# A change to a kernel

A Trainium2 kernel in raw Bass. Each change is traced through the code before it is run; then its result is given, and at the end why.

## The inputs

From the reference program:

~~~python
D_MODEL = 1024
BATCH = 1
SEQ = 128
DEPTH = 2
DEC_BATCH = 1
DEC_SEQ = 256
PAST_LEN = 128
GRID_W = 64
CHUNK = 128
Q_BLOCK = 128
EPS = 1e-6
H_SSD = 8
P_SSD = 64
D_SSD = H_SSD * P_SSD
G_SSD = 2
N_SSD = 64
CONV_W = 5
CONV_DIM = D_SSD + 2 * G_SSD * N_SSD
SSD_PROJ = D_SSD + CONV_DIM + 2 * H_SSD
H_RET = 4
DK_RET = 64
DV_RET = 64
D_RET = H_RET * DV_RET
RET_PROJ = 2 * H_RET * DK_RET + 2 * H_RET * DV_RET
H_MLA = 4
Q_RANK = 256
KV_RANK = 128
NOPE_DIM = 64
ROPE_DIM = 32
V_DIM = 64
D_MLA = H_MLA * V_DIM
MLA_PROJ = Q_RANK + KV_RANK + ROPE_DIM
ROPE_BASE = 10000.0
D_MIX = D_SSD + D_RET + D_MLA
D_IN = SSD_PROJ + RET_PROJ + MLA_PROJ
D_FF = -(-8 * D_MODEL // (3 * 256)) * 256
kernel_name = 'hybrid_ssd_retention_mla_diffusion_step'
~~~

The reference program's inputs, by name, type and shape:

~~~text
x_prompt: float32 [1, 128, 1024]
x_sample: float32 [1, 256, 1024]
c: float32 [1, 1024]
state_ssd: float32 [1, 2, 2, 8, 64, 64]
state_ret: float32 [1, 2, 2, 4, 64, 64]
cache_mla_ckv: float32 [1, 2, 128, 128]
cache_mla_krope: float32 [1, 2, 128, 32]
c_ctx: float32 [1024]
w_ada: float32 [2, 1024, 6144]
b_ada: float32 [2, 6144]
norm1_w: float32 [2, 1024]
w_in: float32 [2, 1024, 2736]
ssd_conv_w: float32 [2, 5, 768]
ssd_conv_b: float32 [2, 768]
ssd_dt_bias: float32 [2, 2, 8]
ssd_A_log: float32 [2, 2, 8]
ssd_D: float32 [2, 8]
ssd_norm_w: float32 [2, 512]
ret_decay_logit: float32 [2, 2, 4]
ret_gn_w: float32 [2, 256]
mla_q_norm_w: float32 [2, 256]
mla_w_uq: float32 [2, 256, 384]
mla_kv_norm_w: float32 [2, 128]
mla_w_ukv: float32 [2, 128, 512]
w_out: float32 [2, 1024, 1024]
norm2_w: float32 [2, 1024]
ffn_w1: float32 [2, 1024, 5632]
ffn_w2: float32 [2, 2816, 1024]
final_norm_w: float32 [1024]
~~~

## The kernel

This version passes the check below. Parts that the changes do not touch are left out, as marked.

~~~python
from contextlib import ExitStack
import numpy as np
import concourse.bass as bass
from concourse import mybir
F32 = mybir.dt.float32
F32R = mybir.dt.float32r
BF16 = mybir.dt.bfloat16
ALU = mybir.AluOpType
ACT = mybir.ActivationFunctionType
AX_X = mybir.AxisListType.X
P = 128
D = 1024
KD = D // P
DEPTH = 2
CTX, LAT = 128, 256
T = CTX + LAT
# ... lines 17 to 20 left out
RANKQ, RANKKV, ROPE, NOPE = 256, 128, 32, 64
DFF = 2816
KF = DFF // P
# ... lines 24 to 26 left out
PADT = T + 8
CONVT = T + 4
CS = (0, 132, 260)
LATC = CS[1]
BLK = KD * 2 * P
N_WIN, N_WOUT, N_F1, N_F2 = 11, 4, KF, 2 * KD
CKV_BLOCK, SIDE = 7, ROPE + 16
# ... lines 34 to 36 left out
TB = T + 2
FFN = N_WIN + N_WOUT
DOWN = FFN + N_F1
PART_TILES = 8
# ... lines 41 to 54 left out
(K_ID, K_ONE, K_EPS, K_BADA, K_FN, K_COND, K_N1, K_SUM, EARLY) = columns(P, P, 1, DEPTH * 48, KD, 2 * KD, DEPTH * KD, 2)
(K_U, K_L, K_SU, K_SL, K_BD, K_PF, K_PB, K_IP, K_IB, K_COS, K_SIN, K_PERM, K_PC, K_SEL, CONSTW) = \
    [EARLY + w for w in columns(*[P] * 9, LAT, LAT, NOPE + ROPE, 2, HS)]
U_RQ, U_RK, U_RV, U_MQ, U_CKV, U_KR, U_Z, U_G = 0, 2, 4, 6, 8, 9, 10, 14
KR0 = NOPE
CUMR = (0, 64, 96)
# ... lines 61 to 66 left out
def program(nc, x_d, const_d, small_d, win_d, wdt_d, wout_d, wf1_d, wf2_d, wada0_d, wada_d, y_d, sssd_d, sret_d, ckv_d, kr_d):
    with ExitStack() as ctx:
        def sb(name, shape, dt=F32, stack=ctx):
            return stack.enter_context(nc.sbuf_tensor(name, shape, dt))
        def sem(name):
            return ctx.enter_context(nc.semaphore(name))
# ... lines 73 to 81 left out
        x_in0 = sem("x_in0")
# ... lines 83 to 87 left out
        w_used = sem("w_used")
        dt_hi = sem("dt_hi")
        dt_split = sem("dt_split")
        kr_in = sem("kr_in")
        dt_used = sem("dt_used")
        ada0_rows = sem("ada0_rows")
        ada0_tr = sem("ada0_tr")
        mod0_ready = sem("mod0_ready")
        hn_ready = sem("hn_ready")
        sq0_ready = sem("sq0_ready")
        tap_ready = sem("tap_ready")
        sq0_pairs = sem("sq0_pairs")
        ada_used = sem("ada_used")
        ada_out = sem("ada_out")
        ada_tr = sem("ada_tr")
# ... lines 103 to 121 left out
        gsq_ready = sem("gsq_ready")
        ms_ready = sem("ms_ready")
        ln_ready = sem("ln_ready")
# ... lines 125 to 130 stand in the diff
        u_ready = sem("u_ready")
        up_raw = sem("up_raw")
        pads_zeroed = sem("pads_zeroed")
        conv_ready = sem("conv_ready")
        v_ready = sem("v_ready")
        dt_taken = sem("dt_taken")
# ... lines 137 to 206 left out
        dve_step = sem("dve_step")
# ... lines 208 to 212 left out
        h_hi, h_lo = sb("h_hi", [P, KD, TB], F32R), sb("h_lo", [P, KD, TB], F32R)
        shifted = sb("shifted", [P, 2, 2, 2])
# ... lines 215 to 223 left out
        modl = sb("modl", [P, 48, 2])
        sel = sb("sel", [P, HS], BF16)
        nv, ny, nt = (sb(n, [P, 2, T]) for n in ("nv", "ny", "nt"))
        with ExitStack() as place:
            mix_b = sb("mix_b", [P, KW2 + 2, T], F32R, place)
        upad = sb("upad", [P, 6, PADT])
        dt_stage = nt[:, 1, 0:KD * SIDE]
        ps = ctx.enter_context(nc.psum_tensor("ps", [P, 8, 512], F32))
# ... lines 232 to 234 left out
        with ExitStack() as region:
            sq = sb("sq", [P, KD, T], F32, region)
# ... lines 237 to 300 left out
        def cc(k, n=P):
            return const[:, k:k + n]
# ... lines 303 to 306 left out
        def over(ap, n):
            return ap.unsqueeze(1).to_broadcast([ap.shape[0], n, ap.shape[1]])
        ident, ones = cc(K_ID), cc(K_ONE)
        tri = (cc(K_U), cc(K_L))
        after = (cc(K_SL), cc(K_SU))
        eps = cc(K_EPS, 1)
        STATE_JOBS = ((0, 0), (0, 1), (1, 0), (2, 1))
        def slot(L, n):
            return (L * NB + n) % 2
        def win_width(n):
            return KD * P if n == CKV_BLOCK else BLK
        def bank(n):
            return 2 * ((n + 1) % 2)
        streams = ((0, 0, CTX), (1, CTX, T))
        block = ctx.enter_context(nc.Block())
        @block.sync
        def _(sp):
# ... lines 324 to 328 left out
            def load_w(L, n, src, width=BLK, i=0, per=0):
                j = slot(L, n)
                sp.wait_ge(w_split, i * per + (L * NB + n + 1))
                sp.dma_start(stage[:, j, 0:width], src).then_inc(stage_in[j], 16)
# ... lines 333 to 339 left out
            for L in range(DEPTH):
# ... lines 341 to 366 left out
                sp.wait_ge(kr_in, L + 1)
                sp.dma_start(ckv_d[L], ck[:, 0:CTX]).then_inc(stored, 16)
                sp.dma_start(kr_d[L], u[KR0:KR0 + ROPE, U_KR, 0:CTX]).then_inc(stored, 16)
# ... lines 370 to 381 left out
                for t in range(3 - 2 * L):
                    load_up(t + L * 2 + N_F1 // 2 - 4)
                    sp.wait_ge(rstd_ready, L * RSTD + 6)
# ... lines 385 to 390 left out
            for k in range(0, KD, 2):
                sp.wait_ge(y_ready, k + 2)
                sp.dma_start(y_d[:, k:k + 2, :], sq[:, k:k + 2, :]).then_inc(stored, 16)
            sp.wait_ge(stored, 16 * (4 * DEPTH + KD // 2))
        @block.tensor
        def _(pe):
            mm, tp = nc.tensor.matmul, nc.tensor.transpose
# ... lines 398 to 408 left out
            def wide_block(L, n, b, i=0, width=TB, beside=None, tiles=2):
                w_ready(L, n, i, 2)
                for s in range(tiles):
                    for k in range(KD):
                        last = split_mm(ps[:, b + s, 0:width], wtile(slot(L, n), tiles * k + s), hk(k, width), k, KD)
                        if beside and (s, k) == (1, 1):
                            beside()
                last.then_inc(w_used, 1)
# ... lines 417 to 429 left out
            def sum_squares(summed, total, squared, newest):
# ... lines 431 to 433 left out
                mm(ps[:, 7, 0:T], ones, newest, start=False, stop=True).then_inc(ms_ready, 1)
            pe.sem_inc(w_used, 2)
            pe.sem_inc(ada_used, 4)
            pe.sem_inc(ada_tr, 1)
            def dt_tile(L, k, width):
                pe.wait_ge(h_ready, L * 16 + k + 1)
                cols = slice(k * SIDE, (k + 1) * SIDE)
                last = split_mm(ps[0:SIDE, 6, 0:width], (dthi[:, cols], dtlo[:, cols]), hk(k, width), k, KD)
                if k == KD - 1:
                    last.then_inc(dt_used, 1)
            def win_tile(L, n, k, width):
                for s in range(2):
                    last = split_mm(ps[:, bank(n) + s, 0:width], wtile(slot(L, n), 2 * k + s), hk(k, width), k, KD)
                if k == KD - 1:
# ... lines 448 to 455 stand in the diff
            pe.wait_ge(zeroed, 2)
            idle_products(8)
            pe.wait_ge(const_in, 16)
            for k in range(KD // 2):
                pe.wait_ge(sq0_pairs, k + 1)
                last = mm(ps[:, 7, 0:T], ones, sq[:, k, :], start=(k == 0), stop=(k == KD // 2 - 1))
            last.then_inc(ms_ready, 1)
            pe.wait_ge(cond_ready, 1)
            def ada0_chunk(m):
# ... lines 465 to 468 left out
                for k in range(KD):
                    j = k % 4
                    last = mm(ps[j * CW:(j + 1) * CW, 4, half], cond[:, k, :], ada0[m][:, k, :], start=(k < 4), stop=(k >= 4))
                    if k == 3:
                        last.then_inc(ada_used, 1)
# ... lines 474 to 483 stand in the diff
            def turn_dt(L):
                pe.wait_ge(dt_taken, L + 1)
                for c in range(NCH):
                    last = tp(ps[:, 5, c * 16:c * 16 + 16], nt[ROPE:SIDE, 0, c * P:c * P + P],
                              const[ROPE:SIDE, K_ID + ROPE:K_ID + SIDE])
                last.then_inc(dt_tr, 1)
            for m in range(2):
                ada0_chunk(m)
                idle_products(1)
                ada0_sum(m)
                idle_products(1)
# ... lines 495 to 517 stand in the diff
                    w_ready(L, 0)
                    for k in range(KD):
                        dt_tile(L, k, TB)
                        win_tile(L, 0, k, TB)
                        if k == 4:
                            sum_squares(L * 12, ny[:, 1, :], L * 16, nv[:, 1, :])
# ... lines 524 to 531 left out
                pe.wait_ge(kr_in, L + 1)
# ... lines 533 to 550 left out
                def turn_values(c, bank):
                    for t in range(4):
                        last = tp(ps[:, bank, t * P:t * P + P], v[:, t, CS[c]:CS[c] + P], ident)
                    last.then_inc(tr_ps, 1)
# ... lines 555 to 561 stand in the diff
                pe.wait_ge(v_ready, L * 6 + 6)
                for c in range(NCH):
                    last = tp(ps[:, 5, P + c * P:P + c * P + P], v[:, 4, CS[c]:CS[c] + P], ident)
                last.then_inc(tr_ps, 1)
                pe.wait_ge(tr_ready, L * 4 + 3)
                ada_turn(L * TURNS + 1, bank=7)
                pe.wait_ge(tr_ready, L * 4 + 4)
                for s, (c, d) in enumerate(STATE_JOBS):
                    pe.wait_ge(vte_ready, L * 4 + s + 1)
                    for g in range(2):
                        last = mm(ps[d * 64:d * 64 + 64, 6 - s // 2 * 2, g * 256:g * 256 + 256],
                                  bt[:, c, g * 64:g * 64 + 64], vte[s][:, g * 256:g * 256 + 256], start=True, stop=True)
# ... lines 574 to 580 stand in the diff
                        last = mm(ps[:, 3, t0:t1], ones, part_sq, start=True, stop=True)
                    last.then_inc(ms_ready, 1)
                pe.wait_ge(cumt_ready, L * 2 + 2)
                pe.wait_ge(sel_ready, 1)
                pe.wait_ge(mod_ready, L * TURNS + 3)
                for c in range(NCH):
                    for g in range(2):
# ... lines 588 to 606 left out
                        if q == 5:
# ... lines 608 to 610 left out
                            pe.wait_ge(u_ready, L * N_WIN + 6)
# ... lines 612 to 683 left out
                pe.wait_ge(u_ready, L * N_WIN + N_WIN)
# ... lines 685 to 712 left out
                for hp in range(2):
                    c0 = C_UKV + hp * 128
                    mm(ps[:, 2 + hp, 0:512], small[:, c0:c0 + 128], ck[:, 0:512], start=True, stop=True).then_inc(k_ps, 1)
# ... lines 716 to 721 left out
                pe.wait_ge(rstd_ready, L * RSTD + 4)
# ... lines 723 to 739 left out
                def wout_tile(half, m, b):
# ... lines 741 to 745 left out
                    last.then_inc(w_used if m % 4 == 3 else wo_ps, 1)
                def wout_part(m, k0, k1):
# ... lines 748 to 750 left out
                    if k1 == KW2:
                        last.then_inc(w_used if m % 4 == 3 else wo_ps, 1)
# ... lines 753 to 815 left out
                for k in range(KD):
                    pe.wait_ge(h_ready, L * 16 + KD + k + 1)
# ... lines 818 to 821 left out
                last.then_inc(w_used, 1)
# ... lines 823 to 841 left out
                def ffn_down(i, m, first=False):
                    pe.wait_ge(x_ready, L * 24 + i * 2 + (2 * KD + m))
                    for j in range(2):
# ... lines 845 to 850 left out
                        last.then_inc(w_used, 1)
# ... lines 852 to 859 left out
        def _(act):
            f = nc.scalar.activation
            def split_hi(L, n, width=BLK, i=0, per=0):
                g = L * NB + n
                act.wait_ge(w_used, i * per + (g + 1))
                act.wait_ge(stage_in[g % 2], i * (8 * per) + 16 * (g // 2 + 1))
                f(whi[:, g % 2, 0:width], stage[:, g % 2, 0:width], ACT.Copy).then_inc(w_hi, 1)
            def split_dt(L):
                act.wait_ge(dt_in, L * 16 + 16)
                act.wait_ge(dt_used, L)
                f(dthi[:], dt_stage, ACT.Copy).then_inc(dt_hi, 1)
            def rstd(val, src, width, inv):
                act.wait_ge(ms_ready, val)
                act.wait_ge(rstd_ready, val)
                y = ny[:, 0:width, :]
                f(y, src, ACT.Ln, bias=eps, scale=inv).then_inc(ln_ready, 1)
                act.wait_ge(ln_ready, val)
                f(y, y, ACT.Exp, scale=-0.5).then_inc(y0_ready, 1)
            def square(k):
                f(sq[:, k, :], x[:, k, :], ACT.Square).then_inc(sq_ready, 1)
            def shifts_high(b):
                f(h_hi[:, :, T:TB], modl[:, b:b + KD, :], ACT.Copy).then_inc(shift_hi, 1)
            def scaled_high(k, a):
                for st, t0, t1 in streams:
                    last = f(h_hi[:, k, t0:t1], x[:, k, t0:t1], ACT.Copy, scale=modl[:, a + k, st:st + 1])
                last.then_inc(h_hi_ready, 1)
            def ffn_tile(L, i, j, width):
# ... lines 887 to 893 left out
                f(hid_hi[:, bass.ds(i * 2 + j, 1), :], (ny, nt)[j][:, 1:2, :], ACT.Copy).then_inc(hid_hi_ready, 1)
            def mix_high(L, k, src):
                if k < 6:
                    act.wait_ge(mix_src, L * 6 + k + 1)
                f(mix_t[k][0], src, ACT.Copy).then_inc(mix_hi, 1)
            def use_exp_and_ln():
                nc.scalar.preload_act_table_set("natural_log_exp_and_others")
            act.dma_start(x[:, 0:KD // 2, :], x_d[:, 0:KD // 2, :]).then_inc(x_in0, 16)
# ... lines 902 to 909 left out
            f(cond[:, :, 0:2], cc(K_COND, 2 * KD).rearrange("p (k s) -> p k s", s=2), ACT.Silu).then_inc(cond_ready, 1)
            act.wait_ge(x_in1, 16)
            for k in range(KD // 2, KD):
                f(sq[:, k, :], x[:, k, :], ACT.Square).then_inc(sq0_ready, 1)
            use_exp_and_ln()
            split_hi(0, 0)
# ... lines 916 to 923 stand in the diff
                if L:
                    rstd(L * RSTD + 1, ps[:, 7:8, 0:T], 1, 1.0 / D)
                def silu_channels(t):
                    act.wait_ge(conv_ready, L * 6 + t + 1)
                    f(v[:, t, :], v[:, t, :], ACT.Silu, bias=sc(C_CB + t)).then_inc(v_ready, 1)
                def split_next(n):
# ... lines 930 to 955 stand in the diff
                                o = (2, LATC + 2 - CTX)[st]
                                dst = upad[:, 2 * n + a, t0 + o:t1 + o]
                            else:
# ... lines 959 to 988 stand in the diff
                f(cum[:].rearrange("p d c h -> p (d c h)"), ps[:, 5, 0:48], ACT.Copy).then_inc(cum_ready, 1)
                f(tedt[:].rearrange("p d c h -> p (d c h)"), ps[:, 5, 48:96], ACT.Exp).then_inc(cum_ready, 1)
                f(cd[:], ps[:, 5, 96:96 + HS], ACT.Exp).then_inc(cum_ready, 1)
                act.wait_ge(cumt_ps, L + 1)
                f(cumt[:], cum_rows, ACT.Copy).then_inc(cumt_hi, 1)
                win_out(2)
                split_next(2)
# ... lines 996 to 1010 stand in the diff
                f(xt[:, 2, :], ps[:, 0, :], ACT.Copy).then_inc(tr_ready, 1)
                act.wait_ge(tr_ps, L * 4 + 4)
                f(bt[:].rearrange("p c n -> p (c n)"), ps[:, 5, P:P + T], ACT.Copy).then_inc(tr_ready, 1)
                use_exp_and_ln()
                act.wait_ge(v_ready, L * 6 + 6)
                for g in range(2):
                    rows = slice(g * 64, g * 64 + 64)
                    for half in range(2):
                        f(cstack[half * 64:half * 64 + 64, g, :], v[rows, 5, CS[1]:CS[1] + LAT], ACT.Copy).then_inc(cc_ready, 1)
                for c in range(NCH):
                    for g in range(2):
# ... lines 1022 to 1033 left out
                        if q == 3:
                            act.wait_ge(u_ready, L * N_WIN + 8)
# ... lines 1036 to 1038 left out
                            for part_sq, t0, t1 in lat_sq:
                                f(part_sq, u[:, U_CKV, t0:t1], ACT.Square).then_inc(gsq_ready, 1)
                        if q == 4:
                            act.wait_ge(ms_ready, L * RSTD + 2)
                            act.wait_ge(rstd_ready, L * RSTD + 2)
# ... lines 1044 to 1047 left out
                        if q == 5:
                            for cr in range(NCH - 1):
                                act.wait_ge(kv_ps, L * 3 + cr + 1)
                                f(kvt[:, cr, :], ps[:, 5 + cr, :], ACT.Copy).then_inc(kv_ready, 1)
# ... lines 1052 to 1054 left out
                            f(kvt[:, NCH - 1, :], ps[:, 5 + NCH - 1, :], ACT.Copy).then_inc(kv_ready, 1)
# ... lines 1056 to 1068 left out
                act.wait_ge(u_ready, L * N_WIN + N_WIN - 1)
                f(u[:, U_Z:U_Z + 4, :], u[:, U_Z:U_Z + 4, :], ACT.Silu).then_inc(gates_ready, 1)
                def take_query(h):
                    act.wait_ge(q_ps, L * HM + h + 1)
                    f(qh[0:96, h, :], ps[0:96, h % 2, 0:T], ACT.Copy).then_inc(q_taken, 1)
                take_query(0)
                take_query(1)
                act.wait_ge(u_ready, L * N_WIN + N_WIN)
# ... lines 1077 to 1079 left out
                f(ck[:, P:2 * P], sc(C_CKV, P), ACT.Copy).then_inc(ck_ready, 1)
                act.wait_ge(kr_in, L + 1)
                f(kr[rrow, 0:CTX], u[rrow, U_KR, 0:CTX], ACT.Copy).then_inc(kr_ready, 1)
                f(kr[rrow, CTX:2 * P], small[rrow, C_KR:C_KR + P], ACT.Copy).then_inc(kr_ready, 1)
                act.wait_ge(ssd_gated, L * 2 + 2)
                act.wait_ge(w_used, L * NB + N_WIN + 2)
# ... lines 1086 to 1092 left out
                for h in range(HM):
                    act.wait_ge(k_ps, L * 2 + h // 2 + 1)
                    f(kh[0:64, h, :], ps[h % 2 * 64:h % 2 * 64 + 64, 2 + h // 2, 0:512], ACT.Copy).then_inc(k_ready, 1)
                for kt in range(4):
                    act.wait_ge(vm_ps, L * 4 + kt + 1)
                    f(vm[:, kt, :], ps[:, 2 if kt % 2 else 7, 0:256], ACT.Copy).then_inc(vm_ready, 1)
                act.wait_ge(centred, L + 1)
                f(ry2[:], ry[:], ACT.Square).then_inc(gsq_ready, 1)
                act.wait_ge(w_used, L * NB + N_WIN + 2)
# ... lines 1102 to 1104 left out
                for i in range(NATT + 2):
# ... lines 1106 to 1112 left out
                    if i >= 2:
# ... lines 1114 to 1118 left out
                        f(pt[:, a % 4 // 2, a % 2, 0:nk * P], ps[:, 2 + a % 2, 0:nk * P], ACT.Copy).then_inc(pt_ready, 1)
# ... lines 1120 to 1146 left out
                def down_square(t):
# ... lines 1148 to 1152 left out
                    f(nv[:, t % 2, :], x[:, t, :], ACT.Square).then_inc(sq_ready, 1)
                use_exp_and_ln()
                if L + 1 < DEPTH:
                    act.wait_ge(fact1, 2)
                    act.wait_ge(w_used, L * NB + DOWN + 2)
# ... lines 1158 to 1169 left out
        def _(dve):
            steps = [0]
            tt, ts, stt = nc.vector.tensor_tensor, nc.vector.tensor_scalar, nc.vector.scalar_tensor_tensor
            def step(ins):
                steps[0] += 1
                ins.then_inc(dve_step, 1)
                dve.wait_ge(dve_step, steps[0])
            def split_lo(L, n, width=BLK, i=0, per=0):
                g = L * NB + n
                dve.wait_ge(w_hi, i * per + (g + 1))
                tt(wlo[:, g % 2, 0:width], stage[:, g % 2, 0:width], whi[:, g % 2, 0:width].bitcast(F32), ALU.subtract)\
                    .then_inc(w_split, 1)
            def split_dt(L):
                dve.wait_ge(dt_hi, L + 1)
                tt(dtlo[:], dt_stage, dthi[:].bitcast(F32), ALU.subtract).then_inc(dt_split, 1)
# ... lines 1185 to 1187 left out
            def ada_mod(turn, p, w=1, bank=4):
                dve.wait_ge(ada_tr, turn + 1)
                for half in range(w):
                    for st in range(2):
                        t0 = (p + half) * PART_TILES
# ... lines 1193 to 1197 left out
            def rstd(val, src, width, inv):
                n, y, t = nv[:, 0:width, :], ny[:, 0:width, :], nt[:, 0:width, :]
                dve.wait_ge(ln_ready, val)
                ts(n, src, -0.5 * inv, -0.5 * EPS, ALU.mult, ALU.add)
                dve.wait_ge(y0_ready, val)
                step(tt(t, y, y, ALU.mult))
                step(tt(t, t, n, ALU.mult))
                stt(n, t, 1.5, y, ALU.add, ALU.mult).then_inc(rstd_ready, 1)
                dve.wait_ge(rstd_ready, val + 1)
            def shifts_low(b, n):
                dve.wait_ge(shift_hi, n)
                tt(h_lo[:, :, T:TB], modl[:, b:b + KD, :], h_hi[:, :, T:TB].bitcast(F32), ALU.subtract)
            def scaled_low(n, k, a):
                dve.wait_ge(h_hi_ready, n)
                for st, t0, t1 in streams:
                    last = stt(h_lo[:, k, t0:t1], x[:, k, t0:t1], modl[:, a + k, st:st + 1], h_hi[:, k, t0:t1].bitcast(F32),
                               ALU.mult, ALU.subtract)
                last.then_inc(h_ready, 1)
            def shifted_from(p, b, tiles=2):
                nc.vector.tensor_copy(shifted[:, p, 0:tiles], ps[:, b:b + tiles, T:TB])
            def mix_low(L, k, src):
                dve.wait_ge(mix_hi, L * KD + k + 1)
                tt(mix_t[k][1], src, mix_t[k][0].bitcast(F32), ALU.subtract).then_inc(mix_ready, 1)
# ... lines 1221 to 1226 left out
            def wout_residual(L, half, m, bank):
                if m % 4 == 3:
                    dve.wait_ge(w_used, L * NB + N_WIN + 2 * half + m // 4 + 3)
# ... lines 1230 to 1232 left out
            def mixer_gates(L):
                dve.wait_ge(mod_ready, L * TURNS + 3)
                nc.vector.tensor_copy(modl[:, 16:24, :], mod[:, base(L, 16), :]).then_inc(gate1_ready, 1)
# ... lines 1236 to 1239 left out
            nc.vector.memset(upad[:], 0.0).then_inc(zeroed, 1)
# ... lines 1241 to 1244 left out
            dve.sem_inc(rstd_ready, 1)
            dve.sem_inc(w_split, 2)
            dve.sem_inc(up_raw, 2)
            dve.wait_ge(x_in0, 16)
            for k in range(KD // 2):
                last = tt(sq[:, k, :], x[:, k, :], x[:, k, :], ALU.mult)
            step(last)
            for k in range(KD // 2):
                dve.wait_ge(sq0_ready, k + 1)
                tt(sq[:, k, :], sq[:, k, :], sq[:, k + KD // 2, :], ALU.add).then_inc(sq0_pairs, 1)
            def ada0_taken(m):
# ... lines 1256 to 1290 stand in the diff
            nc.vector.tensor_copy(sel[:], cc(K_SEL, HS)).then_inc(sel_ready, 1)
            for L in range(DEPTH):
                if L:
                    split_lo(L, 1)
                    rstd(L * RSTD + 1, ps[:, 7:8, 0:T], 1, 1.0 / D)
                def evac(n):
                    dve.wait_ge(w_used, L * NB + n + 3)
                    if n >= 2:
                        dve.wait_ge(u_ready, L * N_WIN + n - 1)
                    b = bank(n)
                    shifted_from(n % 2, b, 1 if n == CKV_BLOCK else 2)
                    if n < 3:
                        tt(upad[:, 2 * n:2 * n + 2, 2:2 + CTX], ps[:, b:b + 2, 0:CTX], over(nv[:, 0, 0:CTX], 2), ALU.mult)
                        last = tt(upad[:, 2 * n:2 * n + 2, LATC + 2:LATC + 2 + LAT], ps[:, b:b + 2, CTX:T],
                                  over(nv[:, 0, CTX:T], 2), ALU.mult)
                    elif n == CKV_BLOCK:
                        last = tt(u[:, U_CKV, :], ps[:, b, 0:T], nv[:, 0, :], ALU.mult)
                    else:
                        last = tt(u[:, 2 * n - 6:2 * n - 4, :], ps[:, b:b + 2, 0:T], over(nv[:, 0, :], 2), ALU.mult)
                    last.then_inc(u_raw, 1)
                def conv_pair(t):
                    dve.wait_ge(tap_ready, L * 6 + t + 2)
                    for w in range(1, CONVW):
                        for a in (t, t + 1):
                            ins = stt(v[:, a, :], upad[:, a, w:w + CONVT], sc(C_CW + w * 6 + a), v[:, a, :], ALU.mult, ALU.add)
                            if w == CONVW - 1:
                                ins.then_inc(conv_ready, 1)
                            elif a == t + 1:
                                step(ins)
                def dt_biased():
                    dve.wait_ge(dt_tr, L + 1)
                    dve.wait_ge(small_in, L * 16 + 16)
                    ts(spx[:, 48:60], sc(C_LGB, 12), -1.0, None, ALU.mult)
                    step(tt(spx[:, 0:48].rearrange("p (c n) -> p c n", c=NCH),
                            ps[:, 5, 0:48].rearrange("p (c n) -> p c n", c=NCH), over(sc(C_DTB, 16), NCH), ALU.add))
                    stt(spp[:], spx[:], -1.0, spx[:], ALU.mult, ALU.max).then_inc(abs_ready, 1)
                def step_sizes():
                    dve.wait_ge(exps_ready, L * 2 + 2)
                    step(ts(spq[:], sps[:], 2.0, None, ALU.add))
                    step(nc.vector.reciprocal(spq[:], spq[:]))
                    step(tt(sps[:], sps[:], spq[:], ALU.mult))
                    step(tt(spq[:], sps[:], sps[:], ALU.mult))
                    step(ts(spp[:], spq[:], 1.0 / 15, None, ALU.mult))
                    for odd in (13, 11, 9, 7, 5, 3):
                        step(stt(spp[:], spp[:], 1.0 / odd, spq[:], ALU.add, ALU.mult))
                    ts(spx[:], spx[:], 0.0, None, ALU.max)
                    step(stt(spp[:], spp[:], 1.0, sps[:], ALU.add, ALU.mult))
                    step(stt(dts[:], spp[:], 2.0, spx[:], ALU.mult, ALU.add))
                    nc.vector.memset(loga_wide[:, 48:80], 0.0)
                    stt(loga.rearrange("p c d h -> p c (d h)"), dts[:, 0:48].rearrange("p (c n) -> p c n", c=NCH), -1.0,
# ... lines 1341 to 1361 stand in the diff
                    dve.wait_ge(dt_taken, L + 1)
                    evac(1)
                    dt_biased()
# ... lines 1365 to 1372 stand in the diff
                dve.wait_ge(cumt_rest, L + 1)
                low = slice(CUMR[1], P)
                nc.vector.tensor_copy(cumt[low, :], rest[low]).then_inc(cumt_ready, 1)
                dve.wait_ge(cumt_ready, L * 2 + 1)
                low = slice(CUMR[2], P)
# ... lines 1378 to 1385 stand in the diff
                       ALU.mult).then_inc(tedt_ready, 1)
                split_lo(L, 5)
                ada_rows(L * 6 + 2)
                h8 = "p (h n) -> p h n"
                dve.wait_ge(h0_copied, L + 1)
                for d, half in enumerate(halves):
                    tt(enter[1 - d][half].rearrange(h8, h=HS), small[half, C_H0S:C_H0S + 512].rearrange(h8, h=HS),
                       cd[half].unsqueeze(2).to_broadcast([64, HS, 64]), ALU.mult).then_inc(hs_decayed, 1)
# ... lines 1394 to 1398 left out
                for d, half in enumerate(halves):
                    tt(enter[1 - d][half], enter[1 - d][half], ps[half, 4, :], ALU.add).then_inc(ssd_state, 1)
# ... lines 1401 to 1406 left out
                for c in range(NCH):
                    for g in range(2):
                        q = 2 * c + g
                        dve.wait_ge(score_ps, L * 6 + q + 1)
                        if q >= 2:
                            dve.wait_ge(amat_ready, L * 6 + q - 1)
                        for d in range(2):
# ... lines 1414 to 1421 stand in the diff
                        if c:
                            dve.wait_ge(ec_ready, L * 8 + 2 * (q - 1))
                        for hh in range(HSG):
                            h = g * HSG + hh
                            last = ts(ew[:, q % 2, hh, :], ps[:, 5, hh * P:hh * P + P], cum[:, 0, c, h:h + 1], None, ALU.subtract)
                        step(last)
# ... lines 1428 to 1444 left out
                        if q == 5:
# ... lines 1446 to 1451 left out
                            stt(ny[:], nt[:], 1.5, ny[:], ALU.add, ALU.mult).then_inc(rstd_ready, 1)
                            dve.wait_ge(rstd_ready, L * RSTD + 3)
                            for m in range(2):
                                uq = u[:, U_MQ + m, :]
                                stt(uq, uq, sc(C_QN + m), ny[:, 0, :], ALU.mult, ALU.mult).then_inc(qn_ready, 1)
                        if q == 1:
                            dve.wait_ge(rexp_ready, L + 1)
                            for d in range(2):
                                for o in range(2):
                                    last = stt(rmt[d][:, o], rmt[d][:, o], 0.125, over(tri[d], 2), ALU.mult, ALU.mult)
                            step(last)
                            tt(rm, rmt[0], rmt[1], ALU.add).then_inc(rmat_ready, 1)
                            ts(ter[:], ter[:], 0.125, None, ALU.mult).then_inc(rmat_ready, 1)
                            fwd, bwd = halves
                            nc.vector.tensor_copy(late_r[bwd, :], enter_r[0][bwd])
                            step(tt(late_r[fwd, :].rearrange(h8, h=HR), enter_r[0][fwd].rearrange(h8, h=HR),
# ... lines 1468 to 1475 stand in the diff
                    dve.wait_ge(rst_ps, L * 4 + s + 1)
                    half = halves[d]
                    if s < 2:
                        last = nc.vector.tensor_copy(rout[half, :], ps[half, 5 + s % 2, 0:256])
                    else:
                        last = tt(enter_r[1 - d][half], enter_r[1 - d][half], ps[half, 5 + s % 2, 0:256], ALU.add)
# ... lines 1482 to 1495 left out
                for c0, t0, t1 in ((0, 0, CTX), (LATC, CTX, T)):
                    z = u[:, U_Z:U_Z + 4, t0:t1]
                    tt(z, z, v[:, 0:4, c0:c0 + t1 - t0], ALU.mult).then_inc(ssd_gated, 1)
# ... lines 1499 to 1506 left out
                dve.wait_ge(kr_in, L + 1)
                step(tt(kr[rrow, 256:512], u[rrow, U_KR, CTX:T], cos, ALU.mult))
                tt(kr[rrow, 256:512], kr[rrow, 256:512], rt[rrow, 0, :], ALU.add).then_inc(kr_ready, 1)
# ... lines 1510 to 1516 left out
                for hp in range(2):
# ... lines 1518 to 1524 left out
                    tt(q, q, rt[rrow], ALU.add).then_inc(q_ready, 1)
                dve.wait_ge(ry_ps, L * 3 + 3)
                nc.vector.tensor_copy(ry[:], ps[:, 0:2, 0:T]).then_inc(ry_taken, 1)
                for m in range(4):
                    z = u[:, U_Z + m, :]
                    stt(z, z, sc(C_SN + m), nv[:, 0, :], ALU.mult, ALU.mult).then_inc(mix_src, 1)
                dve.wait_ge(mu_ps, L + 1)
                dve.wait_ge(ry_taken, L + 1)
                tt(ry[:], ry[:], ps[:, 0:2, 0:T], ALU.subtract).then_inc(centred, 1)
# ... lines 1534 to 1538 left out
                for i in range(NATT + 1):
                    if i in (5, 6):
                        m = i - 5
                        dve.wait_ge(rstd_ready, L * RSTD + 5)
# ... lines 1543 to 1547 left out
                    if i < NATT:
# ... lines 1549 to 1551 left out
                        ts(att[:, 1, i:i + 1], att[:, 0, i:i + 1], -SCALE, None, ALU.mult).then_inc(max_ready, 1)
                    if i >= 1:
# ... lines 1554 to 1558 left out
                        ts(w, w, att[:, 3, a:a + 1], None, ALU.mult).then_inc(p_ready, 1)
                    if i == 1:
                        ada_mod(L * TURNS + 2, L * 6 + 3, 2)
                        dve.wait_ge(ln_ready, L * RSTD + 4)
                        ts(nv[:], ps[:, 5:7, 0:T], -0.5, -0.5 * EPS, ALU.mult, ALU.add).then_inc(halved, 1)
                    if i == 2:
                        dve.wait_ge(y0_ready, L * RSTD + 4)
                        tt(nt[:], ny[:], ny[:], ALU.mult).then_inc(root_step, 1)
                    if i == 3:
                        dve.wait_ge(root_step, L * 2 + 1)
                        dve.wait_ge(halved, L * 2 + 2)
                        tt(nt[:], nt[:], nv[:], ALU.mult).then_inc(root_step, 1)
                    if i == 4:
                        dve.wait_ge(root_step, L * 2 + 2)
                        stt(nv[:], nt[:], 1.5, ny[:], ALU.add, ALU.mult).then_inc(rstd_ready, 1)
# ... lines 1574 to 1580 left out
                split_lo(L, N_WIN + 3)
                dve.wait_ge(mod_ready, L * TURNS + 4)
                nc.vector.tensor_copy(modl[:, 24:32, :], mod[:, base(L, 24), :]).then_inc(fact2, 1)
                stt(modl[:, 32:40, :], mod[:, base(L, 32), :], 1.0, spread(sc(C_N2, KD), 2, [P, KD]), ALU.add,
                    ALU.mult).then_inc(fact2, 1)
# ... lines 1586 to 1592 stand in the diff
                        split_lo(L, FFN)
                scaled_low(L * 16 + 2 * KD, KD - 1, 32)
                split_lo(L, FFN + 1)
                rstd(L * RSTD + 5, ps[:, 7:8, 0:T], 1, 1.0 / D)
                def ffn_tile(i, j, width):
                    t = (ny, nt)[j]
                    dve.wait_ge(w_used, L * NB + i * 2 + (FFN + j + 3))
                    shifted_from(j, 2 * j)
                    tt(t[:], ps[:, 2 * j:2 * j + 2, 0:T], over(nv[:, 0, :], 2), ALU.mult).then_inc(up_raw, 1)
# ... lines 1602 to 1620 left out
                nc.vector.tensor_copy(modl[:, 40:48, :], mod[:, base(L, 40), :]).then_inc(gate2_ready, 1)
                dve.wait_ge(gate2_ready, L + 1)
                if L + 1 < DEPTH:
                    dve.wait_ge(mod_ready, (L + 1) * TURNS + 2)
                    nc.vector.tensor_copy(modl[:, 0:8, :], mod[:, base(L + 1, 0), :]).then_inc(fact1, 1)
                    stt(modl[:, 8:16, :], mod[:, base(L + 1, 8), :], 1.0, spread(cc(K_N1 + (L + 1) * KD, KD), 2, [P, KD]),
                        ALU.add, ALU.mult).then_inc(fact1, 1)
                for j in range(2):
                    ffn_tile(N_F1 // 2 - 1, j, F2BLK)
                for t in range(KD):
                    for j in range(2):
                        if t < KD - 1:
                            split_lo(L, DOWN + 2 * t + j + 2, F2BLK)
                    if t == KD - 1 and L + 1 < DEPTH:
                        split_dt(L + 1)
                        split_lo(L + 1, 0)
                    dve.wait_ge(w_used, L * NB + DOWN + 2 * t + 1 + 3)
                    residual(L, t % 2, t, 40)
# ... lines 1639 to 1645 stand in the diff
                stt(sq[:, k, :], x[:, k, :], cc(K_FN + k, 1), nv[:, 0, :], ALU.mult, ALU.mult).then_inc(y_ready, 1)
        @block.gpsimd
        def _(pool):
            g = nc.gpsimd
            dtv = dts[:, 0:48].rearrange("p (c d h) -> p c d h", c=NCH, d=2)
            for L in range(DEPTH):
# ... lines 1652 to 1660 left out
                pool.wait_ge(kr_in, L + 1)
                back = nt[:].rearrange("p a t -> p (a t)")[:, 0:HSG * P].rearrange("p (h i) -> p h i", h=HSG)
                for c in range(NCH):
                    for gr in range(2):
# ... lines 1665 to 1675 left out
                        g.tensor_tensor(amat[:, q % 2], amat[:, q % 2], back, ALU.add).then_inc(amat_ready, 1)
# ... lines 1677 to 1694 left out
                for k in range(1, KD - 1):
# ... lines 1696 to 1698 left out
                    g.tensor_tensor(sq[:, 0, :], sq[:, 0, :], sq[:, k, :], ALU.add).then_inc(sq_summed, 1)
                if L + 1 < DEPTH:
                    pool.wait_ge(w_used, L * NB + FFN + 2)
                    g.memset(upad[:], 0.0).then_inc(pads_zeroed, 1)
# ... lines 1703 to 1747 left out
def kernel(x_prompt, x_sample, c, state_ssd, state_ret, cache_mla_ckv, cache_mla_krope, c_ctx, w_ada, b_ada, norm1_w,
# ... lines 1749 to 1755 left out
    def tiles(a):
# ... lines 1757 to 1794 left out
        arr(mla_w_ukv).reshape(n, P, HM, 2, 64).transpose(0, 1, 3, 2, 4).reshape(n, P, 512)], axis=2)
# ... lines 1796 to 1817 left out
~~~

## The check

Each version is built for the chip and then run in the instruction-level simulator with its race detector on. The run must end, and the outputs must be finite and agree with the reference within bounds. A version can fail by a data race, a semaphore race, a deadlock, NaN or inf, wrong values, a read of memory that it has not written, or a refusal by the build. The simulator fills memory that was never written with NaN and refuses most reads of bytes that still belong to an earlier tile. The race detector takes semaphore waits and drains, with what follows from them, as order. Queue order serves between TensorE's matmuls and transposes, except in the row-tile case below; on another engine it does not order a compute instruction's write after an earlier compute instruction's read, whatever the distance. It also counts as data races, when nothing orders them, two engines on one PSUM bank and 32-partition quadrant, reads included; two matmuls from different row tiles of one tiling mode into one bank and quadrant; and two Pool instructions in which different Q7 cores both read or both write the same 16 partitions, the cores being counted from each operand's start partition. A wait on an engine's compute instruction covers its earlier compute instructions. Most reads of SBUF or PSUM bytes last written under another tensor's name are refused, padding included.

## Change 1, to the kernel above

~~~diff
--- before.py
+++ after.py
@@ -125,6 +125,7 @@
         y0_ready = sem("y0_ready")
         rstd_ready = sem("rstd_ready")
         shift_hi = sem("shift_hi")
+        fact0 = sem("fact0")
         h_hi_ready = sem("h_hi_ready")
         h_ready = sem("h_ready")
         u_raw = sem("u_raw")
@@ -448,8 +449,8 @@
                     last.then_inc(w_used, 1)
             def win_block(L, n, beside=None):
                 if n >= 2:
-                    pe.wait_ge(u_raw if L else u_ready, n - 1)
-                wide_block(L, n, bank(n), width=TB if L else T, beside=beside, tiles=1 if n == CKV_BLOCK else 2)
+                    pe.wait_ge(u_raw, L * N_WIN + n - 1)
+                wide_block(L, n, bank(n), beside=beside, tiles=1 if n == CKV_BLOCK else 2)
             def idle_products(n):
                 for _ in range(n):
                     mm(ps[:, 2, 0:T], upad[:, 0, 0:P], upad[:, 1, 0:T], start=True, stop=True)
@@ -474,10 +475,8 @@
                 last.then_inc(ada_used, 1)
             def ada0_sum(m):
                 pe.wait_ge(ada0_rows, m + 1)
-                if m == 1:
-                    pe.wait_ge(rstd_ready, 2)
                 for p in range(2):
-                    last = mm(ps[:, 5 + m % 2 * 2, 4 * m + 2 * p:4 * m + 2 * p + 2],
+                    last = mm(ps[:, 5, 4 * m + 2 * p:4 * m + 2 * p + 2],
                               adac[:, m % 2 * 256 + p * P:m % 2 * 256 + p * P + P],
                               const[:, K_SUM:K_SUM + 2], start=True, stop=True)
                 last.then_inc(ada0_tr, 1)
@@ -495,23 +494,21 @@
             for m in range(KD):
                 if m + 2 < KD:
                     ada0_chunk(m + 2)
-                if m == 0:
-                    idle_products(2)
                 if m >= 5:
                     if m == 5:
                         w_ready(0, 1)
-                    win_tile(0, 1, m - 5, T)
-                if m + 2 < KD:
-                    ada0_sum(m + 2)
+                    win_tile(0, 1, m - 5, TB)
                 if m == 0:
                     pe.wait_ge(dt_split, 1)
                     w_ready(0, 0)
-                dt_tile(0, m, T)
-                win_tile(0, 0, m, T)
-            win_tile(0, 1, 3, T)
+                dt_tile(0, m, TB)
+                win_tile(0, 0, m, TB)
+                if m + 2 < KD:
+                    ada0_sum(m + 2)
+            win_tile(0, 1, 3, TB)
             turn_dt(0)
             for k in range(4, KD):
-                win_tile(0, 1, k, T)
+                win_tile(0, 1, k, TB)
             for L in range(DEPTH):
                 if L:
                     pe.wait_ge(dt_split, L + 1)
@@ -555,7 +552,7 @@
                 turn_values(0, 6)
                 turn_values(1, 7)
                 win_block(L, 4)
-                pe.wait_ge(u_raw if L else u_ready, 4)
+                pe.wait_ge(u_raw, L * N_WIN + 4)
                 turn_values(2, 0)
                 for k in range(4, KD):
                     ada_block(L * 6 + 2, k)
@@ -574,7 +571,7 @@
                     last.then_inc(st_ps, 1)
                 def query_sums():
                     pe.wait_ge(gsq_ready, L * 4 + 2)
-                    pe.wait_ge(u_raw if L else u_ready, 9)
+                    pe.wait_ge(u_raw, L * N_WIN + 9)
                     for m in range(2):
                         mm(ps[:, 2, 0:T], ones, q_sq[m], start=(m == 0), stop=(m == 1))
                     for part_sq, t0, t1 in lat_sq:
@@ -916,8 +913,9 @@
             rstd(1, ps[:, 7:8, 0:T], 1, 1.0 / D)
             split_dt(0)
             for m in range(KD):
-                act.wait_ge(hn_ready, m + 1)
-                f(h_hi[:, m, 0:T], sq[:, m, :], ACT.Copy).then_inc(h_hi_ready, 1)
+                act.wait_ge(fact0, m + 1)
+                f(h_hi[:, m, T:TB], modl[:, m, :], ACT.Copy).then_inc(shift_hi, 1)
+                scaled_high(m, 8)
                 if m == 2:
                     split_hi(0, 1)
             for L in range(DEPTH):
@@ -930,26 +928,10 @@
                     if n < N_WIN - 1:
                         split_hi(L, n + 2, win_width(n + 2))
                 def take_rotary_keys():
-                    if L:
-                        act.wait_ge(dt_taken, L + 1)
-                        src = nt[0:ROPE, 0, :]
-                    else:
-                        act.wait_ge(dt_used, 1)
-                        src = ps[0:ROPE, 6, 0:T]
-                    f(u[KR0:KR0 + ROPE, U_KR, :], src, ACT.Copy).then_inc(kr_in, 1)
-                def copy_out(n):
-                    act.wait_ge(w_used, n + 3)
-                    b = bank(n)
-                    if n < 3:
-                        f(upad[:, 2 * n:2 * n + 2, 2:2 + CTX], ps[:, b:b + 2, 0:CTX], ACT.Copy)
-                        last = f(upad[:, 2 * n:2 * n + 2, LATC + 2:LATC + 2 + LAT], ps[:, b:b + 2, CTX:T], ACT.Copy)
-                    elif n == CKV_BLOCK:
-                        last = f(u[:, U_CKV, :], ps[:, b, 0:T], ACT.Copy)
-                    else:
-                        last = f(u[:, 2 * n - 6:2 * n - 4, :], ps[:, b:b + 2, 0:T], ACT.Copy)
-                    last.then_inc(u_ready, 1)
-                def add_shift(n):
-                    act.wait_ge(u_raw, n + 1)
+                    act.wait_ge(dt_taken, L + 1)
+                    f(u[KR0:KR0 + ROPE, U_KR, :], nt[0:ROPE, 0, :], ACT.Copy).then_inc(kr_in, 1)
+                def win_out(n):
+                    act.wait_ge(u_raw, L * N_WIN + n + 1)
                     for a in range(1 if n == CKV_BLOCK else 2):
                         for st, t0, t1 in streams:
                             if n < 3:
@@ -959,30 +941,19 @@
                                 dst = u[:, 2 * n - 6 + a, t0:t1]
                             last = f(dst, dst, ACT.Identity, bias=shifted[:, n % 2, a, st:st + 1])
                     last.then_inc(u_ready, 1)
-                def win_out(n):
-                    (add_shift if L else copy_out)(n)
                 def first_taps(t):
                     act.wait_ge(u_ready, L * N_WIN + t // 2 + 1)
                     for a in (t, t + 1):
                         f(v[:, a, :], upad[:, a, 0:CONVT], ACT.Copy, scale=sc(C_CW + a)).then_inc(tap_ready, 1)
-                if L == 0:
-                    take_rotary_keys()
                 act.wait_ge(small_in, L * 16 + 16)
-                if L == 0:
-                    win_out(0)
-                    split_next(0)
-                else:
-                    split_next(0)
-                    win_out(0)
-                    first_taps(0)
-                    split_next(1)
-                    take_rotary_keys()
+                split_next(0)
+                win_out(0)
+                first_taps(0)
+                split_next(1)
+                take_rotary_keys()
                 f(expa[:], sc(C_ALOG, 16), ACT.Exp).then_inc(exps_ready, 1)
                 act.wait_ge(abs_ready, L + 1)
                 f(sps[:], spp[:], ACT.Exp, scale=-1.0).then_inc(exps_ready, 1)
-                if L == 0:
-                    first_taps(0)
-                    split_next(1)
                 win_out(1)
                 first_taps(2)
                 act.wait_ge(cum_ps, L + 1)
@@ -996,15 +967,11 @@
                 for t in range(4):
                     silu_channels(t)
                 first_taps(4)
-                if L == 0:
-                    win_out(3)
-                    split_next(3)
                 for c in range(2):
                     act.wait_ge(tr_ps, L * 4 + c + 1)
                     f(xt[:, c, :], ps[:, 6 + c, :], ACT.Copy).then_inc(tr_ready, 1)
-                if L:
-                    win_out(3)
-                    split_next(3)
+                win_out(3)
+                split_next(3)
                 for t in range(4, 6):
                     silu_channels(t)
                 act.wait_ge(tr_ps, L * 4 + 3)
@@ -1256,35 +1223,29 @@
                 half = slice(m % 2 * 256, m % 2 * 256 + 256)
                 dve.wait_ge(ada_used, 4 + 2 * m + 2)
                 nc.vector.tensor_copy(adac[:, half], ps[:, 4, half]).then_inc(ada0_rows, 1)
-            def normed(m):
-                tt(sq[:, m, :], x[:, m, :], nv[:, 0, :], ALU.mult)
             def modulated(m):
                 dve.wait_ge(ada0_tr, m + 1)
-                step(tt(modl[:, bass.ds(m, 2, step=8), :],
-                        ps[:, 5 + m % 2 * 2, 4 * m:4 * m + 4].rearrange("p (a s) -> p a s", a=2),
+                step(tt(modl[:, bass.ds(m, 2, step=8), :], ps[:, 5, 4 * m:4 * m + 4].rearrange("p (a s) -> p a s", a=2),
                         const[:, bass.ds(K_BADA + m, 2, step=8)].unsqueeze(2).to_broadcast([P, 2, 2]), ALU.add))
-                step(stt(modl[:, 8 + m, :], modl[:, 8 + m, :], 1.0, cc(K_N1 + m, 1).to_broadcast([P, 2]), ALU.add, ALU.mult))
-                for st, t0, t1 in streams:
-                    last = ts(sq[:, m, t0:t1], sq[:, m, t0:t1], modl[:, 8 + m, st:st + 1], modl[:, m, st:st + 1],
-                              ALU.mult, ALU.add)
-                last.then_inc(hn_ready, 1)
-            def normed_low(m):
-                dve.wait_ge(h_hi_ready, m + 1)
-                tt(h_lo[:, m, 0:T], sq[:, m, :], h_hi[:, m, 0:T].bitcast(F32), ALU.subtract).then_inc(h_ready, 1)
+                stt(modl[:, 8 + m, :], modl[:, 8 + m, :], 1.0, cc(K_N1 + m, 1).to_broadcast([P, 2]), ALU.add, ALU.mult)\
+                    .then_inc(fact0, 1)
+                dve.wait_ge(fact0, m + 1)
+            def low(m):
+                dve.wait_ge(shift_hi, m + 1)
+                tt(h_lo[:, m, T:TB], modl[:, m, :], h_hi[:, m, T:TB].bitcast(F32), ALU.subtract)
+                scaled_low(m + 1, m, 8)
+            ada0_taken(0)
             split_lo(0, 0)
-            ada0_taken(0)
-            rstd(1, ps[:, 7:8, 0:T], 1, 1.0 / D)
             ada0_taken(1)
-            normed(0)
             for m in range(KD):
                 modulated(m)
                 if m == 0:
                     split_dt(0)
+                low(m)
+                if m == 1:
+                    rstd(1, ps[:, 7:8, 0:T], 1, 1.0 / D)
                 if m == 3:
                     split_lo(0, 1)
-                if m < KD - 1:
-                    normed(m + 1)
-                normed_low(m)
                 if m + 2 < KD:
                     ada0_taken(m + 2)
             dve.wait_ge(rest_in, 16)
@@ -1341,21 +1302,15 @@
                         over(expa[:], NCH), ALU.mult, ALU.mult).then_inc(loga_ready, 1)
                     ts(lg[:], dts[:, 48:60], -1.0, None, ALU.mult).then_inc(loga_ready, 1)
                 dve.wait_ge(dt_used, L + 1)
-                if L == 0:
-                    nc.vector.tensor_copy(nt[ROPE:SIDE, 0, :], ps[ROPE:SIDE, 6, 0:T]).then_inc(dt_taken, 1)
-                    dt_biased()
-                    split_lo(L, 2)
-                    step_sizes()
-                    split_lo(L, 3)
-                    conv_pair(0)
-                else:
+                if True:
                     side = slice(0, SIDE)
                     nc.vector.tensor_copy(shifted[side, 1, 0, :], ps[side, 6, T:TB])
                     step(tt(nt[side, 0, :], ps[side, 6, 0:T], nv[side, 0, :], ALU.mult))
                     for st, t0, t1 in streams:
                         last = ts(nt[side, 0, t0:t1], nt[side, 0, t0:t1], shifted[side, 1, 0, st:st + 1], None, ALU.add)
                     last.then_inc(dt_taken, 1)
-                    dve.wait_ge(pads_zeroed, L)
+                    if L:
+                        dve.wait_ge(pads_zeroed, L)
                     evac(0)
                     split_lo(L, 2)
                     conv_pair(0)
@@ -1365,8 +1320,7 @@
                     split_lo(L, 3)
                     step_sizes()
                 conv_pair(2)
-                if L:
-                    evac(2)
+                evac(2)
                 dve.wait_ge(cumt_hi, L + 1)
                 rest = ny[:].rearrange("p a t -> p (a t)")
                 tt(rest, cum_rows, cumt[:], ALU.subtract).then_inc(cumt_rest, 1)
@@ -1378,8 +1332,7 @@
                 tt(cumt[low, :], rest[low], cumt[low, :], ALU.subtract).then_inc(cumt_ready, 1)
                 split_lo(L, 4)
                 conv_pair(4)
-                if L:
-                    evac(3)
+                evac(3)
                 dve.wait_ge(cum_ready, L * 3 + 3)
                 for d in range(2):
                     tt(tedt[:, d], tedt[:, d], dts[:, 0:48].rearrange("p (c d h) -> p d c h", c=NCH, d=2)[:, d],
@@ -1414,8 +1367,7 @@
                             tt(stm[:, d, g, :], ps[:, 7, 0:P], tri[d], ALU.mult).then_inc(stm_ready, 1)
                         if c and g == 0:
                             skip(c - 1)
-                        if L:
-                            evac(4 + q)
+                        evac(4 + q)
                         dve.wait_ge(row_ps, L * 6 + q + 1)
                         if q >= 2:
                             dve.wait_ge(y_ps, L * 6 + q - 1)
@@ -1468,8 +1420,7 @@
                                        cdr[fwd].unsqueeze(2).to_broadcast([64, HR, 64]), ALU.mult))
                             step(tt(enter_r[0][bwd].rearrange(h8, h=HR), enter_r[0][bwd].rearrange(h8, h=HR),
                                        cdr[bwd].unsqueeze(2).to_broadcast([64, HR, 64]), ALU.mult))
-                if L:
-                    evac(10)
+                evac(10)
                 skip(NCH - 1)
                 def ret_end(s):
                     c, d = STATE_JOBS[s]
@@ -1586,7 +1537,7 @@
                 for m in range(KD):
                     wout_residual(L, 1, m, SECOND[m % 4])
                     if m == 0:
-                        shifts_low(24, 2 * L + 1)
+                        shifts_low(24, KD + 2 * L + 1)
                     else:
                         scaled_low(L * 16 + KD + m, m - 1, 32)
                     if m == 5:
@@ -1639,7 +1590,7 @@
                     if L + 1 < DEPTH:
                         if t == 0:
                             dve.wait_ge(fact1, 2)
-                            shifts_low(0, 2 * L + 2)
+                            shifts_low(0, KD + 2 * L + 2)
                         scaled_low((L + 1) * 16 + t + 1, t, 8)
             rstd(RSTD * DEPTH + 1, ps[:, 7:8, 0:T], 1, 1.0 / D)
             for k in range(KD):
~~~

### Trace

1. The diff, hunk by hunk.
 - New semaphore `fact0`.
 - `win_block`: the waits become `u_raw, L * N_WIN + n - 1`, and the width becomes TB.
 - `ada0_sum`: every output goes to PSUM bank 5 (it was `5 + m % 2 * 2`, banks 5 and 7), and the `rstd_ready, 2` wait is gone.
 - PE layer 0 loop: width TB, `ada0_sum(m + 2)` moves after `dt_tile`/`win_tile`, and two idle products go.
 - `turn_values` and `query_sums` wait on `u_raw` in both layers.
 - ACT: the h_hi loop waits on `fact0`, writes h_hi columns T:TB, then calls `scaled_high(m, 8)`.
 - ACT: `copy_out` goes, `win_out` is the shift add in both layers, and the order of blocks is unified.
 - DVE: `normed`/`normed_low` go; `modulated` reads bank 5 only; `low(m)` writes h_lo; `rstd(1, ...)` moves after `low(1)`.
 - DVE: `evac(n)` runs in layer 0 too, through the side/`shifted` path, and the `shifts_low` counts gain KD.

2. `fact0` and `shift_hi` counts. `modulated(m)` increments `fact0` once, so it stands at m + 1 afterwards. ACT waits `fact0, m + 1`, then increments `shift_hi` to m + 1 and `h_hi_ready` to m + 1. DVE `low(m)` waits `shift_hi, m + 1`, and `scaled_low(m + 1, m, 8)` waits `h_hi_ready, m + 1`. After eight trips `shift_hi` is 8. In layer 0 the later waits are `KD + 2L + 1` = 9 and `KD + 2L + 2` = 10, one increment for each `shifts_high` call. The counts agree.

3. Are the modl bytes ready for ACT? The first op in `modulated` is stepped. It writes modl columns m and 8 + m. The second rewrites column 8 + m and increments `fact0`. A wait on that instruction covers the earlier one, and `dve.wait_ge(fact0, m + 1)` guards the DVE's own reads. Closed.

4. Does the start-up order hang? ACT `rstd(1)` waits `ms_ready` and `rstd_ready` 1 (preset by `sem_inc(rstd_ready, 1)`) and its own `ln_ready`. It needs nothing from DVE's later `rstd`. PE trip m = 0: chunk(2), then `dt_split` 1, which DVE gives after `modulated(0)`. Then `dt_tile(0, 0)` waits `h_ready` 1 from `low(0)`, and then `ada0_sum(2)` waits `ada0_rows` 3 from `ada0_taken(2)`. DVE `ada0_taken(2)` waits `ada_used` 4 + 4 + 2 = 10, which chunk(2) at the head of the PE trip supplies. No cycle appears in the printed lines. Trip m = 5 issues no `low`-dependent wait ahead of its source: `win_tile(0, 1, 0, TB)` reads h tile 0, which is complete.

5. Bank 5 in `ada0_sum` and `modulated`. The write is `mm(ps[:, 5, 4 * m + 2 * p:...], ...)`, with `last.then_inc(ada0_tr, 1)`. The read is `ps[:, 5, 4 * m:4 * m + 4]` after `dve.wait_ge(ada0_tr, m + 1)`. The columns of different m are disjoint, but the bank and all four quadrants are the same. Can sum(m + 1) on PE run while `modulated(m)` reads?
 - Before the loop, DVE issues `ada0_taken(0)`, `split_lo(0, 0)`, `ada0_taken(1)`; the loop starts with `modulated(0)`.
 - PE issues chunk(0), idle, sum(0), idle, chunk(1), idle, sum(1).
 - sum(1) waits only `ada0_rows, 2`. `ada0_taken(1)` gives that increment, and it stands ahead of `modulated(0)` in the DVE order.
 - `modulated(0)` waits only `ada0_tr, 1`, which sum(0) supplied.
 - So after `ada0_rows` = 2, PE writes bank 5 columns 4:8 while DVE reads bank 5 columns 0:4. Neither waits for the other.

6. Does another wait close it indirectly? For sum(1) before `modulated(0)`, DVE would need `ada0_tr` 2; it asks for 1. For sum(1) after it, PE would need an increment made after the read, such as `fact0`, `h_ready`, `dt_split` or `ada0_rows` 3. The first PE wait of that kind is `pe.wait_ge(dt_split, 1)`, which comes after sum(1). The body of `ada0_chunk` is partly left out, but chunk(1) cannot wait on anything after `modulated(0)`: `ada0_taken(1)` itself waits on chunk(1)'s `ada_used` 8, and it stands ahead of `modulated(0)`. The pair stays open.

7. A middle trip. PE at m = 2: `dt_tile(0, 2, TB)` waits `h_ready` 3, then sum(4) waits `ada0_rows` 5, given by `ada0_taken(4)` at the end of DVE trip 2. The next DVE op is `modulated(3)`. It waits `ada0_tr` 4, which sum(3) already gave in PE trip 1, and reads bank 5. sum(4) writes bank 5 at the same point. The same gap is open. The last pair is sum(7) in PE trip 5 against `modulated(6)`. It repeats in every trip.

8. Did the older layout have this gap? With `5 + m % 2 * 2`, sum(m + 1) used the other bank. sum(m + 2), which shares the bank, waits `ada0_rows` m + 3, given after `modulated(m)`. So the alternation supplied the separation. The PSUM page of the Trainium skill says that a TensorE write and a VectorE read in the same bank and quadrant collide even at disjoint columns, and the check counts that as a race.

9. Bank 7. The removed `rstd_ready, 2` wait protected the sum(1) write to bank 7 from the `rstd` reads. With all sums in bank 5, nothing printed in the start-up phase writes bank 7 after the sum of squares. Closed.

10. Layer 0 evacuation. `evac(0)` waits `w_used` 3 (preset 2 plus block 0), reads bank 2 and writes `upad`, which was zeroed by the DVE memset. It reads `nv[:, 0, :]`, which `rstd(1)` has written and waited on. `dt_stage` lies in nt half 1, while `rstd` with width 1 uses nt half 0. PE `win_block(0, 2)` waits `u_raw` 1, from `evac(0)`. ACT `win_out(0)` waits `u_raw` 1, and `shifted` is filled by DVE before that increment. Columns T:TB of banks and h tiles are written by `low` and the ACT line before `h_ready`. These close.

11. The name `low`. The function is called before the DVE layer loop, and `low = slice(...)` rebinds it only inside that loop. All calls precede the rebinding, so the build does not trip.

12. Weighing. The fault met first is the unordered pair on PSUM bank 5: PE `ada0_sum(1)` against the DVE read in `modulated(0)`. Both are released by `ada0_taken(1)` with no edge between them, and the pair recurs for each m up to 6. No hang, semaphore ambiguity or build fault was found ahead of it. The forecast is a data race, in the form of a PSUM bank conflict.

Verdict before the run: it fails with a data race (chance of passing: 4 in 100).

### Result

The version failed with a data race.

~~~text
PsumBankConflict: PSUM bank conflict (core 0): PE WRITE(ps) and the earlier DVE READ(ps) both use PSUM bank 5, partitions 0-31, and nothing orders them: the earlier instruction is DVE instruction #14 and engine PE is only synchronized with DVE instructions through #13.
Prior Instruction I-6275 : DVE TensorTensor wait:S[ada0_tr]>=1 out=[dt.float32@modl_set:[[96, 128], [16, 2], [1, 2]]] in=[dt.float32@ps_set+2560:[[4096, 128], [1, 4]], dt.float32@const_set+257:[[2165, 128], [8, 2], [0, 2]]] op=AluOpType.add  update:S[dve_step]++1
Current Instruction I-500 :  PE Matmult wait:S[ada0_rows]>=2 out=[dt.float32@ps_set+2564:[[4096, 128], [1, 2]]] in=[dt.float32@const_set+393:[[2165, 128], [1, 2]], dt.float32@adac_set+256:[[512, 128], [1, 128]]] start_tensor_calc=True stop_tensor_calc=True tile_size=(128, 128) tile_position=(0, 0) 
~~~

## Trying a fix

Step 5 found it: the PE write waiting `ada0_rows` >= 2 is `ada0_sum(1)`, and DVE instruction #14, waiting `ada0_tr` >= 1, is `modulated(0)`. Each later sum must wait until `fact0` shows that the previous bank 5 read has ended; alternating with bank 7 would meet the moved `rstd`.

~~~diff
--- before.py
+++ after.py
@@ -476,4 +476,6 @@
             def ada0_sum(m):
                 pe.wait_ge(ada0_rows, m + 1)
+                if m:
+                    pe.wait_ge(fact0, m)
                 for p in range(2):
                     last = mm(ps[:, 5, 4 * m + 2 * p:4 * m + 2 * p + 2],
~~~

`fact0` at m follows `modulated(m - 1)`, including its stepped bank 5 read. That read needs only sum(m - 1), and `ada0_taken(m)` before it needs chunk(m), which PE issues ahead of sum(m), so no cycle appears. Every `fact0` increment is on a DVE compute instruction, and a wait on one covers the earlier ones. The main risk is a second fault in layer 0's new evacuation path, where some lines are left out. Chance of passing: 83 in 100.

The patched version passed the check.

The pass confirms that `pe.wait_ge(fact0, m)` orders the bank 5 accesses without a deadlock; the patched version was not run on a chip. It cures the fault and gives up the overlap of sum(m) with `modulated(m - 1)`. "must wait" is too strong: no printed line uses bank 1 before sum(1), so that sum could go there instead of waiting. "needs only sum(m - 1)" omits earlier DVE waits, such as `low(m - 2)`. "no cycle appears" rests partly on left-out `ada0_chunk` lines.

## Why change 1 failed

The rule that decides the case is in the check and in the Trainium skill's PSUM page: bank × quadrant, not address. Before the change, the alternating bank kept `ada0_sum(m + 1)` away from the read in `modulated(m)`, and `ada0_rows` ordered the next sum of the same bank. An overlap on a chip can raise `PSUM_COLLISION`, and the read can return wrong data, near the edge of the overlap even without the error; whether the two overlap there was not run.

The trace in hindsight. The forecast was right, and by the true cause: steps 5 and 6 found the reported pair and showed that no other wait orders it, and step 8 named the lost bank alternation. Recounted: `ada_used` 8 and 10, `ada0_rows` 5 against `ada0_tr` 4, and the last pair `ada0_sum(7)` with `modulated(6)` all hold.

One sentence of step 10 is false: `low` and the ACT line write columns T:TB of the h tiles only, while those columns of the PSUM banks are written by the PE matmuls of width TB. Step 10 also names only bank 2 for `evac(0)`, which reads banks 2 and 3. Step 12 says that `ada0_taken(1)` releases both accesses; it releases only `ada0_sum(1)`, while `modulated(0)` follows it in the DVE order and has its wait met by `ada0_sum(0)`, as step 5 has it. None of these slips touches the forecast.

Steps 2, 4 and 6 lean on left-out lines: the `shifts_high` calls and part of `ada0_chunk`. The patched version's pass supports the counts of step 2 and the no-hang reading of step 4, with one wait on `fact0` added. Step 11's reading also holds, since the failing version was built before its run reported the race, and the patched version keeps the name `low`.

To carry over. When a change moves PSUM outputs into one bank, check that each access is ordered, before or after, against every access by another engine to that bank and quadrant, not only to the same columns.
